# A change to a kernel

A Trainium2 kernel in Tile. Each change is traced through the code before it is run; then its result is given, and at the end why.

## The inputs

From the reference program:

~~~python
D_MODEL = 1024
BATCH = 1
SEQ = 1024
DEPTH = 1
DEC_BATCH = 8
DEC_SEQ = 1
PAST_LEN = 2048
PAGE_SIZE = 128
ATTN_HEADS = 8
KV_HEADS = 2
HEAD_DIM = 64
GQA_GROUP = ATTN_HEADS // KV_HEADS
ATTN_WIDTH = ATTN_HEADS * HEAD_DIM
KV_WIDTH = KV_HEADS * HEAD_DIM
WINDOW = 128
BLOCK = WINDOW
GDN_HEADS = 4
GDN_DK = 128
GDN_DV = 128
GDN_KEY_WIDTH = GDN_HEADS * GDN_DK
GDN_VAL_WIDTH = GDN_HEADS * GDN_DV
GDN_CONV_DIM = 2 * GDN_KEY_WIDTH + GDN_VAL_WIDTH
CONV_W = 4
CHUNK = 64
MIX_WIDTH = ATTN_WIDTH + GDN_VAL_WIDTH
IN_WIDTH = ATTN_WIDTH + 2 * KV_WIDTH + GDN_CONV_DIM + GDN_VAL_WIDTH + 2 * GDN_HEADS
D_FF = 4 * D_MODEL
EPS = 1e-6
kernel_name = 'hymba_swa_sink_alibi_gated_deltanet_step'
_first_inputs = setup_inputs
_narrow_inputs = setup_inputs
~~~

The reference program's inputs, by name, type and shape:

~~~text
x_prompt: float32 [1, 1024, 1024]
x_sample: float32 [8, 1, 1024]
state_conv: float32 [1, 8, 3, 1536]
cache_win_k: float32 [1, 8, 128, 2, 64]
cache_win_v: float32 [1, 8, 128, 2, 64]
state_gdn: float32 [1, 8, 4, 128, 128]
norm_mix_pre: float32 [1, 1024]
w_in: float32 [1, 1024, 2824]
attn_sinks: float32 [1, 8]
conv_w: float32 [1, 4, 1536]
gdn_a_log: float32 [1, 4]
gdn_dt_bias: float32 [1, 4]
gdn_norm: float32 [1, 128]
w_out: float32 [1, 1024, 1024]
norm_mix_post: float32 [1, 1024]
norm_ffn_pre: float32 [1, 1024]
w_up: float32 [1, 1024, 4096]
w_down: float32 [1, 4096, 1024]
norm_ffn_post: float32 [1, 1024]
~~~

## The kernel

This version passes the check below. Parts that the changes do not touch are left out, as marked.

~~~python
import math
from contextlib import ExitStack
import numpy as np
import concourse.bass as bass
import concourse.tile as tile
from concourse import mybir
F32 = mybir.dt.float32
F32R = mybir.dt.float32r
AF = mybir.ActivationFunctionType
ALU = mybir.AluOpType
AX = mybir.AxisListType
PSUM = bass.MemoryType.PSUM
P = 128
DM = 1024
KD = DM // P
L = 1024
NT = L // P
NB = 8
TOK = L + NB
HA = 512
HB = TOK - HA
HJ = HB // 2
NH = 4
NQ = 8
NBH = NB * NH
WIN = 128
DFF = 4096
EPS = 1e-6
QO, KO, VO, GO, ZO, ABO = 0, 512, 640, 768, 2304, 2816
GP = 4
SH = [P, GP, P]
QSC = float(128 ** -0.5)
CST_U, CST_UP, CST_SG, CST_DM, CST_LV = 0, 128, 256, 384, 640
CST_E = CST_LV + 2 * 128
CST_N = CST_E + 256
DEC_N = WIN + 1
def _constants():
    i = np.arange(P)
    c = np.zeros((P, CST_N), np.float32)
    c[:, CST_U:CST_U + P] = (i[:, None] <= i[None, :])
    c[:, CST_UP:CST_UP + P] = (i[None, :] >= i[:, None])
    c[:, CST_SG:CST_SG + P] = np.where(i[None, :] < i[:, None], -1.0, 1.0)
    dist = P + i[:, None] - np.arange(2 * P)[None, :]
    c[:, CST_DM:CST_DM + 2 * P] = np.where((dist >= 0) & (dist <= WIN), -dist, -1e30)
    c[:, CST_E:] = np.eye(16).reshape(256)
    for l in range(2):
        b = 16 << l
        bi, bj = i[:, None] // b, i[None, :] // b
        c[:, CST_LV + l * P:CST_LV + (l + 1) * P] = (bi % 2 == 0) & (bj == bi + 1)
    h = np.arange(64) % 8
    d = (-(128.0 - np.arange(129))[None, :] * 8.0 * (2.0 ** -(h + 1.0))[:, None]).astype(np.float32)
    sel = np.zeros((P, 2, 8), np.float32)
    for p in range(P):
        if p % 32 >= 24:
            sel[p, (p // 32) % 2, p % 32 - 24] = 1.0
    return np.eye(P, dtype=np.float32), c, d, sel.reshape(P, 16)
class _Ev:
    def __init__(self, n=1):
        self.n, self.t = n, 0.0
    def done(self):
        return self.n <= 0
DBG = None
LOG = None
class _Sched:
    def __init__(self):
        self.t = dict(pe=0.0, act=0.0, dve=0.0, pool=0.0, dge=0.0, dma=0.0)
        self.cur = 0.0
        self.chains = []
        self.seq = 0
        self.banks, self.why, self.last = None, None, None
    LAT = dict(pe=100.0, act=110.0, dve=140.0, pool=190.0)
    def op(self, eng, cost, ins=None):
        s = max(self.t[eng], self.cur - 100.0 if eng == "pe" and self.last == "pe" else self.cur)
        self.last = eng
        if LOG is not None:
            LOG.append((getattr(getattr(ins, "ins", ins), "name", None), eng, s, s + cost))
        self.t[eng] = s + cost
        self.cur = s + cost + self.LAT[eng]
    def dma(self, nbytes, n=1):
        s = max(self.t["dge"], self.cur) + 475.0 * n
        self.t["dge"] = s
        e = max(self.t["dma"], s + 650.0) + max(60.0 * n, nbytes / 360.0)
        self.t["dma"] = e
        self.cur = e + 1250.0
    def signal(self, ev):
        ev.n -= 1
        ev.t = max(ev.t, self.cur)
    def spawn(self, gen, prio):
        self.seq += 1
        self.chains.append([prio, self.seq, gen, self.t["pe"], None, 0])
        self.chains.sort(key=lambda c: (c[0], c[1]))
# ... lines 92 to 105 left out
        self.cur, self.last = c[3], None
# ... lines 107 to 161 left out
class _Banks:
    def __init__(self, pool, n):
        self.pool, self.free, self.used = pool, [0.0] * n, []
    def when(self, n):
        return sorted(self.free)[n - 1]
    def take(self, shape, name):
        i = min((i for i in range(len(self.free)) if i not in self.used), key=lambda i: self.free[i])
        self.used.append(i)
        return self.pool.tile(shape, F32, tag=f"ch{i}", name=name)
    def end_step(self, t):
        for i in self.used:
            self.free[i] = t
        self.used = []
class _Slots:
    def __init__(self, n):
        self.free = [(0.0, i) for i in range(n)]
    def ok(self, n=1):
        return lambda: len(self.free) >= n
    def take(self):
        self.free.sort()
        return self.free.pop(0)
    def give(self, i, t):
        self.free.append((t, i))
def _body(ctx, tc, I, C, O):
    nc = tc.nc
    sp = nc.sync
    S = _Sched()
    def n_of(ap):
        n = 1
        for d in ap.shape[1:]:
            n *= d
        return n
    def MM(out, lhsT, rhs, start, stop, cost=None, **kw):
        ins = nc.tensor.matmul(out, lhsT=lhsT, rhs=rhs, start=start, stop=stop, **kw)
        n = n_of(rhs)
        if cost is None:
            cost = max(107.0, n / 2.4) + 3 if rhs.dtype == F32R else max(60.0, n * 4 / 2.4 + 3)
        S.op("pe", cost, ins)
    def TR(out, in_, idn):
        ins = nc.tensor.transpose(out, in_, idn)
        S.op("pe", 109.0, ins)
    def A(out, in_, func=AF.Copy, **kw):
        ins = nc.scalar.activation(out, in_, func, **kw)
        S.op("act", n_of(in_) / 1.2 + 110 + (90 if "accum_out" in kw else 0), ins)
    def _e(eng):
        return nc.vector if eng == "dve" else nc.gpsimd
    def TT(out, a, b, op, eng="dve"):
        ins = _e(eng).tensor_tensor(out=out, in0=a, in1=b, op=op)
        n = n_of(out)
        S.op(eng, n / 0.96 + 70 if eng == "dve" else (170 * n + 460 if op == ALU.pow else 2.2 * n + 60), ins)
    def STT(out, a, s, b, op0, op1):
        ins = nc.vector.scalar_tensor_tensor(out=out, in0=a, scalar=s, in1=b, op0=op0, op1=op1)
        S.op("dve", n_of(out) / 0.96 + 70, ins)
    def TS(out, a, s1, op0, s2=None, op1=None, eng="dve"):
        if op1 is None:
            ins = _e(eng).tensor_scalar(out=out, in0=a, scalar1=s1, scalar2=None, op0=op0)
        else:
            ins = _e(eng).tensor_scalar(out=out, in0=a, scalar1=s1, scalar2=s2, op0=op0, op1=op1)
        S.op(eng, n_of(out) / 0.96 + 80, ins)
    def CP(out, a, eng="dve"):
        ins = _e(eng).tensor_copy(out, a)
        S.op(eng, n_of(out) / 0.96 + 70, ins)
    def RED(out, a, op):
        ins = nc.vector.tensor_reduce(out=out, in_=a, axis=AX.X, op=op)
        S.op("dve", n_of(a) / 0.96 + 70, ins)
    def f32(ap):
        return ap.bitcast(F32)
    def bc(ap, shape):
        return ap.to_broadcast(shape)
    def par(*fs):
        c0 = S.cur
        m = c0
        for f in fs:
            S.cur = c0
            f()
            m = max(m, S.cur)
        S.cur = m
    cp = ctx.enter_context(tc.tile_pool(name="cst", bufs=1))
    ident = cp.tile([P, P], F32, name="ident")
    nhalf = cp.tile([P, 64], F32, name="nhalf")
    ones = cp.tile([P, P], F32, name="ones")
    wp = ctx.enter_context(tc.tile_pool(name="wp", bufs=2))
    hp = ctx.enter_context(tc.tile_pool(name="hp", bufs=1))
    xp = ctx.enter_context(tc.tile_pool(name="xp", bufs=2))
    right = ExitStack()
    mp = right.enter_context(tc.tile_pool(name="mp", bufs=1, side="right"))
    accp = ctx.enter_context(tc.tile_pool(name="accp", bufs=1, space=PSUM))
    chp = ctx.enter_context(tc.tile_pool(name="chp", bufs=1, space=PSUM))
    axp = ctx.enter_context(tc.tile_pool(name="axp", bufs=1, space=PSUM))
    dram = ctx.enter_context(tc.tile_pool(name="x1d", bufs=1, space=bass.MemoryType.DRAM))
    x1d = dram.tile([TOK, DM], F32, name="x1d")
    S.banks = B = _Banks(chp, 3)
    accs = _Slots(4)
    kst = ExitStack()
    kp = kst.enter_context(tc.tile_pool(name="kp", bufs=1))
    at = kst.enter_context(tc.tile_pool(name="at", bufs=1))
    g1 = kst.enter_context(tc.tile_pool(name="g1", bufs=1))
    cst = kp.tile([P, CST_N], F32, name="cst_sb")
    def new_h(g):
        n = HB if g else HA
        return (hp.tile([P, KD, n], F32R, tag=f"h{g}h", name=f"h{g}h"),
                hp.tile([P, KD, n], F32R, tag=f"h{g}l", name=f"h{g}l"))
    def rows(g):
        return [(t, P) for t in range(4 * g, 4 * g + 4)] + ([(8, NB)] if g else [])
    def x_src(t):
        return I["x_prompt"][0, t * P:(t + 1) * P, :] if t < 8 else I["x_sample"][:, 0, :]
    units = []
    wt = {}
    def w_dma(i):
        if i >= len(units):
            return
        srcs, shape, _ = units[i]
        raw = wp.tile([P] + shape, F32, tag="wr", name="wr")
        for sl, src in srcs:
            sp.dma_start(out=raw[sl], in_=src)
        keep = S.cur
        S.cur = S.t["pe"]
        S.dma(P * 4 * shape[0] * shape[1], len(srcs))
        wt[i] = [raw, None, None, S.cur]
        S.cur = keep
    def w_split(i):
        if i >= len(units):
            return
        _, shape, eng = units[i]
        raw = wt[i][0]
        if shape[-1] == 8:
            hi = wp.tile([P, KD, P], F32R, tag="wh", name="wst")
            keep = S.cur
            S.cur = max(S.t["pe"], wt[i][3])
            nc.gpsimd.memset(f32(hi), 0.0)
            S.op("pool", 600)
            CP(hi[:, :, 0:8], raw)
            TT(hi[:, :, 8:16], raw, f32(hi[:, :, 0:8]), ALU.subtract)
            wt[i] = [raw, hi, None, S.cur]
            S.cur = keep
            return
        hi = wp.tile([P] + shape, F32R, tag="wh", name="wh")
        lo = wp.tile([P] + shape, F32R, tag="wl", name="wl")
        keep = S.cur
        S.cur = max(S.t["pe"], wt[i][3])
        A(hi, raw)
        TT(lo, raw, f32(hi), ALU.subtract, eng)
        wt[i] = [raw, hi, lo, S.cur]
        S.cur = keep
    def rsq_a(out, ss, n):
        TS(ss, ss, 1.0 / n, ALU.mult, EPS, ALU.add, eng="pool")
        TT(out, ss, nhalf[:ss.shape[0], :ss.shape[-1]], ALU.pow, "pool")
    def to_h(xn, n, hs, t):
        o = (t % 4) * P if t < 8 else HA
        dh, dl = hs[0][:, :, o:o + n], hs[1][:, :, o:o + n]
        for q in range(2):
            yield 1
            ps = B.take([P, 4, P], "trp")
            for j in range(4):
                TR(ps[:, j, :n], xn[:n, (4 * q + j) * P:(4 * q + j + 1) * P], ident[:n, :n])
            A(dh[:, 4 * q:4 * q + 4, :], ps[:, :, :n])
            TT(dl[:, 4 * q:4 * q + 4, :], ps[:, :, :n], f32(dh[:, 4 * q:4 * q + 4, :]), ALU.subtract)
    ss0 = kp.tile([P, 9], F32, name="ss0")
    rs0 = kp.tile([P, 9], F32, name="rs0")
    def first_norm(t, n, xt, xn, wb, hs, ev, after=None):
        if after is not None:
            yield after
        S.cur = max(S.cur, S.t["pe"] + 2500.0)
# ... lines 325 to 333 left out
    KT = kp.tile([P, TOK], F32, name="KT")
    Vt = kp.tile([P, 8, P], F32, name="Vt")
    VTd = kp.tile([P, NB], F32, name="VTd")
    AB = kp.tile([P, 9, 8], F32, name="AB")
    bet = kp.tile([P, 9, NH], F32, name="bet")
    gg = kp.tile([P, 9, NH], F32, name="gg")
    Gc = kp.tile([P, NT, NH], F32, name="Gc")
    eG = kp.tile([P, NT, NH], F32, name="eG")
    cw = kp.tile([P, 12, 4], F32, name="cw")
    cc = kp.tile([P, 12, 3], F32, name="cc")
    sct = kp.tile([P, 12, 24], F32, name="sct")
    LC = kp.tile([P, 12, 11], F32, name="LC")
    gn = kp.tile([P, 1], F32, name="gn")
    snk = kp.tile([P, NQ], F32, name="snk")
    snk8 = kp.tile([P, NQ], F32, name="snk8")
    dtb = kp.tile([P, NH], F32, name="dtb")
    alg = kp.tile([P, NH], F32, name="alg")
    Sst = [kp.tile([P, P], F32, name=f"S{h}") for h in range(NH)]
# ... lines 352 to 356 left out
    ev_v = [[_Ev() for _ in range(NH)] for _ in range(2)]
# ... lines 358 to 364 left out
    mix = [None, None]
    hs = [None, None]
    xa = mp.tile([P, 4, DM], F32, tag="m0", name="xa")
    xb = mp.tile([P, 4, DM], F32, tag="m1", name="xb")
# ... lines 369 to 376 left out
    nc.scalar.dma_start(out=wb, in_=I["norm_mix_pre"][0:1, :].partition_broadcast(P))
    sp.dma_start(out=ident, in_=C["ident"])
    for t in range(1, 4):
        sp.dma_start(out=xts[t], in_=x_src(t))
    w_in = I["w_in"][0].rearrange("(k p) f -> p k f", p=P)
    cwr = kp.tile([48, P], F32, name="cwr")
    nc.scalar.dma_start(out=cwr, in_=I["conv_w"][0].rearrange("i (u p) -> (i u) p", p=P))
    nc.scalar.dma_start(out=dtb, in_=I["gdn_dt_bias"][0:1, :].partition_broadcast(P))
# ... lines 385 to 390 left out
    def setup_chain():
        S.cur = S.t["pe"] + 4000.0
        A(alg, alg, AF.Exp)
        TS(snk8, snk, 8.0, ALU.mult)
        TS(gn, gn, 0.5, ALU.mult)
        yield 1
        cps = B.take([P, 4, 12], "cps")
        TR(cps.rearrange("p i u -> p (i u)"), cwr, ident[:48, :48])
        TS(cw, cps.rearrange("p i u -> p u i"), 0.5, ALU.mult)
        S.signal(ev_cw)
# ... lines 401 to 421 left out
    def h1_chain():
        yield ev_h[0]
        yield S.t["pe"] + 40000.0
        hs[1] = new_h(1)
        for i, (t, n) in enumerate(rows(1)):
            xt = xts[2 + i % 2]
            sp.dma_start(out=xt[:n], in_=x_src(t))
            yield from first_norm(t, n, xt, xns[2], wb, hs[1], ev_h[1])
        mix[1] = mp.tile([P, 8, HB], F32, tag="m1", name="mix1")
    S.spawn(h1_chain(), 3)
    def acc_take(n):
        return [accs.take() for _ in range(n)]
    def acc_tile(i, name):
        return accp.tile([P, 512], F32, tag=f"acc{i}", name=name)
    exs = _Slots(3)
    def ex_take(name):
        _, i = exs.take()
        return i, g1.tile([P, 3 + HB], F32, tag=f"ext{i}", name=name)
    def gates(g, ps, bank):
# ... lines 441 to 455 left out
        for lo, hi, n in ((0, 4, P), (4, 5, NB)):
# ... lines 457 to 471 left out
        yield
        TS(t1[:, :, 4:8], ey[:, :, 4:8], 1.0, ALU.add)
        TS(t1[:, :, 0:4], ey[:, :, 0:4], 2.0, ALU.add)
        nc.vector.reciprocal(t1, t1)
        S.op("dve", 400)
        CP(bet[:, ts], t1[:, :, 4:8])
        TT(s_, ey[:, :, 0:4], t1[:, :, 0:4], ALU.mult)
        TT(t2, s_, s_, ALU.mult)
        TS(t3, t2, 1.0 / 17, ALU.mult, 1.0 / 15, ALU.add)
        for m in (13, 11, 9, 7, 5, 3, 1):
            TT(t3, t3, t2, ALU.mult)
            TS(t3, t3, 1.0 / m, ALU.add)
        TT(t3, t3, s_, ALU.mult)
        TS(av, av, 0.0, ALU.max)
        STT(t3, t3, 2.0, av, ALU.mult, ALU.add)
        STT(gg[:, ts], t3, -1.0, bc(alg.unsqueeze(1), sh), ALU.mult, ALU.mult)
        exs.give(ei, S.cur)
        yield 1
        gps = B.take([P, GP * NH], "gps")
# ... lines 491 to 496 left out
    kqs, vts = _Slots(3), _Slots(1)
    kq_of, vt_of = {}, {}
    def psv(ps, g):
        m = (HB if g else HA) // len(ps)
        return [(p[:, :m], slice(j * m, (j + 1) * m)) for j, p in enumerate(ps)]
    def conv(kind, h, g, ps, bank):
        u = (4 + h, h, 8 + h)[kind]
        if kind == 0:
# ... lines 505 to 507 left out
            kq_of[g, h] = (i, g1.tile([P, GP, 2, P], F32, tag=f"kq{i}", name="kq"))
        if kind == 2:
# ... lines 510 to 512 left out
            vt_of[g, h] = (i, g1.tile(SH, F32, tag=f"vT{i}", name="vT"))
# ... lines 514 to 522 left out
        c0 = S.cur
        for p, sl in psv(ps, g):
# ... lines 525 to 530 left out
        else:
            CP(LC[:, u, :], ext[:, HA:HA + 11], "pool")
            S.signal(ev_lc)
        dst = vt_of[g, h][1] if kind == 2 else kq_of[g, h][1][:, :, kind, :]
        def win(i):
            return ext[:, i:i + HA].rearrange("p (t f) -> p t f", t=GP)
        TS(dst, win(0), cw[:, u, 0:1], ALU.mult)
        for i in range(1, 4):
            STT(dst, win(i), cw[:, u, i:i + 1], dst, ALU.mult, ALU.add)
        yield
        A(win(0), dst, AF.Tanh)
        yield
        STT(dst, win(0), 1.0, dst, ALU.add, ALU.mult)
# ... lines 544 to 549 left out
        for p, sl in psv(ps, g):
            A(th[:, sl], p, AF.Tanh, scale=0.5)
        yield
        for p, sl in psv(ps, g):
# ... lines 554 to 561 left out
    def lv(l):
        return bc(cst[:, CST_LV + l * P:CST_LV + (l + 1) * P].unsqueeze(1), SH)
    def gt(shape, name, **kw):
        return g1.tile(shape, F32, tag=name, name=name, **kw)
    BS = 16 * P + 16
    TS_ = 8 * BS
    Ad = dram.tile([1, GP * TS_], F32, name="Ad")
    Zd = dram.tile([1, 2 * GP * TS_], F32, name="Zd")
    def dview(base, w, dims):
        return bass.AP(tensor=base.tensor, offset=base.offset + w * GP * TS_, ap=dims)
    full = [[P, P], [TS_, GP], [1, P]]
    blks = [[BS, 32], [P, 16], [1, 16]]
    zt = g1.tile(SH, F32, tag="Am", name="zt")
# ... lines 575 to 580 left out
    def gdn_prep(h, g):
# ... lines 582 to 587 left out
        Fd = gt(SH, "Fd")
        eGr = g1.tile(SH, F32, tag="Y", name="eGr")
        Fu = g1.tile(SH, F32, tag="T", name="Fu")
# ... lines 591 to 598 left out
        def gs(shape, name):
            return g1.tile(shape, F32, tag=f"{name}{gi}", name=name)
        egl, rr, co = gs([P, GP], "egl"), gs([P, GP, 2], "rr"), gs([P, 3, GP], "co")
        W, QK, kd, bv = gs(SH, "W"), gs(SH, "QK"), gs(SH, "kd"), gs(SH, "bv")
        TT(Fu, Fd, bc(up, SH), ALU.mult, "pool")
        CP(egl, eGr[:, :, P - 1], "pool")
        S.cur = S.t["pe"]
        ki, kq = kq_of[g, h]
        yield 2
        kps, qps = B.take(SH, "kps"), B.take(SH, "qps")
        for ps, j in ((kps, 0), (qps, 1)):
            for t in range(GP):
                TR(ps[:, t, :], kq[:, t, j, :], ident)
        A(qps, qps, AF.Square)
        keep = S.cur
        S.cur = S.t["pe"] + 100
        TT(kd, kps, bc(Fd[:, :, P - 1:P], SH), ALU.mult)
        A(kps, kps, AF.Square)
        S.cur = max(S.cur, keep)
        RED(rr[:, :, 1], qps, ALU.add)
        RED(rr[:, :, 0], kps, ALU.add)
        TS(rr[:, :, 0], rr[:, :, 0], EPS, ALU.add)
        TS(rr[:, :, 1], rr[:, :, 1], float(P), ALU.mult, EPS * P, ALU.add)
# ... lines 622 to 624 left out
        bvk, brk2, c1 = (co[:, i, :] for i in range(3))
        osc = rr[:, :, 1]
# ... lines 627 to 631 left out
        for t2 in range(2):
# ... lines 633 to 638 left out
            for t in range(2):
                tt = 2 * t2 + t
                STT(Am[:, tt, :], kkq[:, t, 0, :], brk2[:, tt:tt + 1], Fd[:, tt, :], ALU.mult, ALU.mult)
            TT(QK[:, 2 * t2:2 * t2 + 2, :], kkq[:, :, 1, :], Fu[:, 2 * t2:2 * t2 + 2, :], ALU.mult)
        qd = kq[:, :, 1, :]
        TT(qd, qd, eGr, ALU.mult, "pool")
        S.cur = S.t["dve"]
        yield
        sp.dma_start(out=dview(Ad, 0, full), in_=Am)
        S.dma(262144)
        yield
        Ab = g1.tile([32, 16, 16], F32, tag="Ab", name="Ab")
        sp.dma_start(out=Ab, in_=dview(Ad, 0, blks))
        S.dma(65536)
        yield
        TW = g1.tile([32, 2, 16, 16], F32, tag="Y", name="TW")
# ... lines 655 to 670 left out
        T = gt(SH, "T")
        sp.dma_start(out=T, in_=dview(Zd, 0, full))
        sp.dma_start(out=W, in_=dview(Zd, 1, full))
        S.dma(524288, 2)
        keep = S.cur
        S.cur = S.t["pe"]
        yield ev_v[g][h]
        yield 1
        vi, vT = vt_of[g, h]
        vps = B.take(SH, "vps")
        for t in range(GP):
            TR(vps[:, t, :], vT[:, t, :], ident)
        TT(bv, vps, bc(bvk.unsqueeze(2), SH), ALU.mult)
        vts.give(vi, S.cur)
        S.cur = max(S.cur, keep)
        yield
        for l in range(2):
            yield 1
            yps = B.take(SH, "yps")
            for t in range(GP):
                MM(yps[:, t, :], Am[:, t, :], W[:, t, :], True, True)
            Y = gt(SH, "Y")
# ... lines 693 to 708 left out
        Y6 = g1.tile([64, GP, 64], F32, tag="Y", name="Y6")
# ... lines 710 to 717 left out
    def gdn_scan(h, g):
        yield ev_stage[h, g]
        gi, W, QK, kd, bv, egl, c1, osc = ready[h, g]
        ki, kq = kq_of[g, h]
# ... lines 722 to 724 left out
        for t in range(GP):
# ... lines 726 to 734 left out
            yield 1
            ups = B.take([P, P], "ups")
            MM(ups, W[:, t, :], rp, True, True)
            ut = gt([P, P], "ut")
            CP(ut, ups)
            yield 1
            so = B.take([P, 2, P], "so")
            MM(so[:, 0, :], kd[:, t, :], ut, True, True)
            if not first:
                MM(so[:, 1, :], qd[:, t, :], St, True, False)
            MM(so[:, 1, :], QK[:, t, :], ut, first, True)
            if first:
                CP(St, so[:, 0, :])
            else:
                STT(St, St, egl[:, t:t + 1], so[:, 0, :], ALU.mult, ALU.add)
            nxt = S.cur
            TS(kq[:, t, 0, :], so[:, 1, :], osc[:, t:t + 1], ALU.mult)
            A(so[:, 1, :], so[:, 1, :], AF.Square, scale=osc[:, t:t + 1], accum_out=oss[:, t:t + 1])
            B.end_step(S.cur)
            if t < GP - 1:
# ... lines 755 to 773 left out
    def gdn_all(stage):
        for g in range(2):
            for h in range(NH):
                yield from stage(h, g)
    dmk = cst[:, CST_DM:CST_DM + 2 * P]
    def k_post(g, ps, bank):
        for p, sl in psv(ps, g):
            A(KT[:, g * HA + sl.start:g * HA + sl.stop], p)
        for b in bank:
            accs.give(b, S.cur)
        S.signal(ev_K[g])
        yield
    def v_post(g, ps, bank):
        VT = mix[g][:, 3, :]
        for p, sl in psv(ps, g):
# ... lines 789 to 792 left out
        vps = B.take(SH, "vtp")
# ... lines 794 to 799 left out
    def q_post(c, g, ps, bank):
        if c == 3:
            yield ev_V[g]
        for p, sl in psv(ps, g):
            A(mix[g][:, c, sl], p)
        for b in bank:
            accs.give(b, S.cur)
        S.signal(ev_Q[g][c])
        yield
    def attend(g, c0, t, w):
        lo = 0 if t else P
        kks = (0, 1) if t else (1,)
        qo = (t - 4 * g) * P
        scs = [at.tile([P, 2, 2 * P], F32, tag=f"sc{w}{i}", name="sc") for i in range(2)]
        pTs = [s_.rearrange("p c (k q) -> p (c k q)", k=2).rearrange("p (k c q) -> p k c q", k=2, c=2) for s_ in scs]
        sm = at.tile([P, 2, 3, 2], F32, tag=f"sm{w}", name="sm")
        for i in range(2):
            yield 1
            r = slice(64 * i, 64 * i + 64)
            sps = B.take([P, 2, 2 * P], "sps")
            for c in range(2):
                MM(sps[:, c, lo:], mix[g][r, c0 + c, qo:qo + P], KT[r, (t - 1) * P + lo:(t + 1) * P], True, True)
            for c in range(2):
                STT(scs[i][:, c, lo:], dmk[:, lo:], 8.0 * 2.0 ** -(4 * i + c0 + c + 1), sps[:, c, lo:],
                    ALU.mult, ALU.add)
        for i in range(2):
            hd = slice(4 * i + c0, 4 * i + c0 + 2)
            m, es = sm[:, i, 0, :], sm[:, i, 1, :]
            RED(m, scs[i][:, :, lo:], ALU.max)
            TT(m, m, snk8[:, hd], ALU.max)
            TS(m, m, -0.125, ALU.mult)
            TT(es, snk[:, hd], m, ALU.add)
        yield
        for i in range(2):
            A(sm[:, i, 1, :], sm[:, i, 1, :], AF.Exp)
            for c in range(2):
                A(scs[i][:, c, lo:], scs[i][:, c, lo:], AF.Exp, bias=sm[:, i, 0, c:c + 1], scale=0.125,
                  accum_out=sm[:, i, 2, c:c + 1])
        yield
        den = sm[:, :, 2, :]
        TT(den, den, sm[:, :, 1, :], ALU.add)
        nc.vector.reciprocal(den, den)
        S.op("dve", 100)
        for i in range(2):
            for c in range(2):
                TS(scs[i][:, c, lo:], scs[i][:, c, lo:], sm[:, i, 2, c:c + 1], ALU.mult)
        for i in range(2):
            yield 1
            pps = B.take([P, 2, 2, P], "pps")
            for kk in kks:
                for c in range(2):
                    TR(pps[:, kk, c, :], scs[i][:, c, kk * P:(kk + 1) * P], ident)
            A(pTs[i][:, kks[0]:], pps[:, kks[0]:])
        yield
        o = axp.tile([P, 2, P], F32, tag="ax", name="oa")
        for kk in kks:
            for i in range(2):
                r = slice(64 * i, 64 * i + 64)
                MM(o[r].rearrange("p c q -> p (c q)"), Vt[:, t - 1 + kk, r],
                   pTs[i][:, kk].rearrange("p c q -> p (c q)"), kk == kks[0], kk == 1, cost=230.0)
# ... lines 860 to 863 left out
    def attention(w):
        while at_tasks:
            g, c0, t = at_tasks.pop(0)
            for e in (ev_K[g], ev_V[g], ev_Q[g][c0], ev_Q[g][c0 + 1]):
                if not e.done():
                    yield e
            yield from attend(g, c0, t, w)
# ... lines 871 to 904 left out
    dd = {}
    def carve(names, base, shape):
        n = 1
        for d in shape:
            n *= d
        o = dd["o"]
        dd["o"] = o + n
        ap = base[:, o:o + n]
        if len(shape) == 2:
            ap = ap.rearrange("p (a b) -> p a b", a=shape[0])
        elif len(shape) == 3:
            ap = ap.rearrange("p (a b c) -> p a b c", a=shape[0], b=shape[1])
        return ap
    def decode_alloc():
        dd["S0"] = hp.tile([P, NH, NB, P], F32, tag="h0h", name="S0")
        dd["d"] = hp.tile([P, KD * HA], F32, tag="h0l", name="dec")
        dd["o"] = 0
        d = dd["d"]
        for nm, shp in (("kc", (NB, P)), ("vc", (NB, P)), ("KdT", (NB, WIN + 1)),
                        ("sd", (WIN + 1,)), ("dcs", (WIN + 1,)), ("md", (5,)), ("pdT", (2, 64)), ("nv", (NB, 8)),
                        ("dx", (12, NB)), ("qkn", (2, NBH)), ("dgb", (3, NBH)), ("du", (NBH,)), ("do", (NBH,)),
                        ("dt", (NBH,)), ("dw", (64,))):
            dd[nm] = carve(nm, d, shp)
        dd["Qz"] = d[:, 0:NB * 64].rearrange("p (b r) -> p b r", b=NB)
        sp.dma_start(out=dd["kc"], in_=I["cache_win_k"][0].rearrange("b t k d -> t b (k d)"))
# ... lines 930 to 935 left out
    def decode_attention():
# ... lines 937 to 958 left out
        sdp = B.take([64, WIN + 1], "sdp")
        for b in range(NB):
            MM(sdp, Qz[:, b, :], KdT[:, b, :], b == 0, b == NB - 1)
        sd, md = dd["sd"][0:64], dd["md"][0:64]
        sk = md[:, 4:5]
        TT(sd, sdp, dd["dcs"][0:64], ALU.add)
        yield
        RED(md[:, 0:1], sd, ALU.max)
        STT(md[:, 0:1], sk, 8.0, md[:, 0:1], ALU.mult, ALU.max)
        TS(md[:, 0:1], md[:, 0:1], -0.125, ALU.mult)
        yield
        A(md[:, 1:2], sk, AF.Exp, bias=md[:, 0:1])
        A(sd, sd, AF.Exp, bias=md[:, 0:1], scale=0.125, accum_out=md[:, 2:3])
        yield
        TT(md[:, 3:4], md[:, 1:2], md[:, 2:3], ALU.add)
        nc.vector.reciprocal(md[:, 3:4], md[:, 3:4])
        TS(sd, sd, md[:, 3:4], ALU.mult)
        yield 1
# ... lines 977 to 979 left out
        pdT = dd["pdT"]
# ... lines 981 to 985 left out
        nv = dd["nv"]
# ... lines 987 to 1017 left out
        dps = B.take([P, 2 * NBH], "dps")
# ... lines 1019 to 1049 left out
        S.cur = S.t["dve"] + 60
# ... lines 1051 to 1076 left out
    def proj_cols():
        ks = lambda h: [("k", h), ("q", h), ("v", h), ("z", h)]
        return ks(0) + [("K", 0), ("V", 0), ("Q", 0), ("Q", 1)] + ks(1) + ks(2) + ks(3) + [("Q", 2), ("Q", 3)]
    def unit_cols(kd, h):
        if kd == "Q":
            return [QO + 64 * h, QO + 64 * (4 + h)]
        return [{"k": GO + 512, "q": GO, "v": GO + 1024, "z": ZO, "K": KO, "V": VO}[kd] + (h * P if kd in "kqvz" else 0)]
# ... lines 1084 to 1086 left out
        for kd, h in proj_cols():
# ... lines 1088 to 1091 left out
    U_W = len(units)
    w_out = I["w_out"][0]
    KORD = [4, 0, 1, 5, 6, 7, 2, 3]
# ... lines 1095 to 1107 left out
    U_F = len(units)
    w_up = I["w_up"][0].rearrange("(k p) f -> p k f", p=P)
    w_dn = I["w_down"][0].rearrange("(k p) d -> p k d", p=P)
    NU = DFF // P
# ... lines 1112 to 1119 left out
    def unit_begin():
        i = st["u"]
        st["u"] += 1
        return i
    def fm_unit(g, hv, wh, wl, out, m):
        for k in range(KD):
            for ci, (w, x) in enumerate(((wh, 0), (wh, 1), (wl, 0))):
                for j, p in enumerate(out):
                    MM(p[:, :m], w[:, k, :], hv[x][:, k, j * m:(j + 1) * m],
                       k == 0 and ci == 0, k == KD - 1 and ci == 2)
                yield
    def acc_get(n):
        while len(accs.free) < n:
            yield accs.ok(n)
        got = [accs.take() for _ in range(n)]
        if max(t for t, _ in got) > S.t["pe"]:
            S.why = "acc"
            yield float(max(t for t, _ in got))
        return [i for _, i in got]
    def stream():
        w_dma(0)
        nc.scalar.dma_start(out=cst, in_=C["cst"])
        w_dma(1)
        w_split(0)
        for g in range(2):
# ... lines 1145 to 1148 left out
            if g == 0:
                mix[0] = mp.tile([P, 8, HA], F32, tag="m0", name="mix0")
# ... lines 1151 to 1187 left out
        hy = hp.tile([P, 4, DM], F32, tag="h1h", name="hy")
        hx = hp.tile([P, 4, DM], F32, tag="h1l", name="hx")
        ssA = cp.tile([P, 5, 2], F32, name="ssA")
        ssB = cp.tile([P, 5, 2], F32, name="ssB")
# ... lines 1192 to 1203 left out
        yp = ctx.enter_context(tc.tile_pool(name="yp", bufs=1))
        st["yp"] = yp
        ysB = [yp.tile([P, DM], F32, tag=f"y{i}", name="yB") for i in range(5)]
        nw = [yp.tile([P, DM], F32, tag=f"nw{i}", name="nw") for i in range(2)]
        st["sel"] = yp.tile([P, 16], F32, name="sel")
        sp.dma_start(out=st["sel"], in_=C["sel"])
        for r_, nm in ((0, "norm_mix_post"), (1, "norm_ffn_pre")):
            sp.dma_start(out=nw[r_], in_=I[nm][0:1, :].partition_broadcast(P))
        xrs = [yp.tile([P, DM], F32, tag=f"xr{i}", name="xr") for i in range(2)]
        yield ev_dec
        yield from contract(1, lambda k: mix[1][:, k, :], 8, KORD, ev_mix[1], ysB, ssB, True, nw[0])
        right.close()
        h2[1] = new_h(1)
        post_w_all(1, ysB, ssB, xrs, nw[1], h2[1], ev2[1])
        up_p = ctx.enter_context(tc.tile_pool(name="u2", bufs=1))
        for g in range(2):
# ... lines 1220 to 1223 left out
            u2 = [up_p.tile([P, 4, HB], F32, tag=f"u2_{i}", name=f"u2_{i}") for i in range(8)]
# ... lines 1225 to 1233 left out
                ps = [acc_tile(b, "ups") for b in bank]
# ... lines 1235 to 1239 left out
            ys = [yp.tile([P, DM], F32, tag=f"y{i}", name="yF") for i in range(5 if g else 4)]
            if g == 0:
                nw3 = yp.tile([P, DM], F32, tag="nw0", name="nw3")
                sp.dma_start(out=nw3, in_=I["norm_ffn_post"][0:1, :].partition_broadcast(P))
            xf = [hp.tile([P, 4, DM], F32, tag="h0h", name="xf"), hp.tile([P, 1, DM], F32, tag="h0l", name="xf4")]
# ... lines 1245 to 1250 left out
    def relu2(g, ps, bank, dst, ev):
        rl = st["yp"].tile([P, HB], F32, tag="rl", name="rl", bufs=2)
        for p, sl in psv(ps, g):
            A(rl[:, sl], p, AF.Relu)
        for b in bank:
            accs.give(b, S.cur)
        yield
        n = HB if g else HA
        TT(dst, rl[:, :n], rl[:, :n], ALU.mult, "pool")
        S.signal(ev)
    def contract(g, chunk, nch, order, evs, ys, ss, dec, w):
        seq = [(dh, q) for dh in range(2) for q in range(nch)]
        sp_ = {}
        def split(s_):
# ... lines 1265 to 1268 left out
            xh = xp.tile([P, HA], F32R, tag="xh", name="xh")
            xl = xp.tile([P, HA], F32R, tag="xl", name="xl")
# ... lines 1271 to 1278 left out
        for s_, (dh, q) in enumerate(seq):
# ... lines 1280 to 1282 left out
            if q == 0:
                bank = yield from acc_get(4)
                acc = [acc_tile(b, "acc") for b in bank]
                dps = axp.tile([P, 256], F32, tag="ax", name="dacc") if dec else None
            if dec and j == 0:
                for jj in range(2):
                    if not evs[order[q + jj]].done():
# ... lines 1290 to 1321 left out
    def evac(ps, bank, n, y, ss, i, dh, w):
        c = slice(dh * 512, (dh + 1) * 512)
        TT(y[:n, c], ps[:n, :], w[:n, c], ALU.mult)
        A(ps[:n, :], ps[:n, :], AF.Square, accum_out=ss[:n, i, dh:dh + 1])
        if bank is not None:
            accs.give(bank, S.cur)
        S.signal(ss_ev[id(ss)][i])
        yield
    def dec_evac(dps, y, ss, dh, w):
        dsb = st["yp"].tile([P, 256], F32, tag="dsb", name="dsb")
        CP(dsb, dps)
        yield 1
        ps = B.take([P, 512], "dps2")
        for ch in range(2):
            MM(ps[:NB, 256 * ch:256 * ch + 256], st["sel"][:, 8 * ch:8 * ch + 8], dsb, True, True)
        yield from evac(ps, None, NB, y, ss, 4, dh, w)
    def resid(y, n, ssr, res):
        TT(ssr[:n, 0:1], ssr[:n, 0:1], ssr[:n, 1:2], ALU.add, "pool")
        rsq_a(ssr[:n, 1:2], ssr[:n, 0:1], DM)
        yield
        STT(y[:n], y[:n], ssr[:n, 1:2], res[:n], ALU.mult, ALU.add)
    def post_w(g, i, t, n, y, ss, xr, wpre, h2, ev):
        S.cur = S.t["pe"]
# ... lines 1345 to 1357 left out
    def post_w_all(g, ys, ss, xrs, wpre, h2, ev):
        rs = rows(g)
        evs = [_Ev() for _ in rs]
        def one(i):
            if i >= 2:
                yield evs[i - 2]
            yield from post_w(g, i, *rs[i], ys[i], ss, xrs[i % 2], wpre, h2, ev)
            S.signal(evs[i])
        for i in range(len(rs)):
            S.spawn(one(i), 1)
    def post_f(g, i, t, n, y, ss, xr):
        yield ss_ev[id(ss)][i]
        yield from resid(y, n, ss[:, i, :], xr)
        sp.dma_start(out=O["y_p"][0, t * P:(t + 1) * P, :] if t < 8 else O["y_s"][:, 0, :], in_=y[:n])
    st["mixer"] = 7
    def counted(gen):
        yield from gen
        st["mixer"] -= 1
# ... lines 1376 to 1383 left out
_INS = ['x_prompt', 'x_sample', 'state_conv', 'cache_win_k', 'cache_win_v', 'state_gdn', 'norm_mix_pre', 'w_in',
        'attn_sinks', 'conv_w', 'gdn_a_log', 'gdn_dt_bias', 'gdn_norm', 'w_out', 'norm_mix_post', 'norm_ffn_pre',
        'w_up', 'w_down', 'norm_ffn_post']
_OUTS = [('y_p', (1, L, DM)), ('y_s', (NB, 1, DM)), ('p_conv', (1, 1, 3, 1536)), ('p_cache_k', (1, 1, WIN, 2, 64)),
         ('p_cache_v', (1, 1, WIN, 2, 64)), ('p_gdn', (1, 1, NH, P, P)), ('s_conv', (1, NB, 3, 1536)),
         ('s_cache_k', (1, NB, WIN, 2, 64)), ('s_cache_v', (1, NB, WIN, 2, 64)), ('s_gdn', (1, NB, NH, P, P))]
def kernel(**inputs):
# ... lines 1391 to 1393 left out
    arrays, I, C, O = {}, {}, {}, {}
    for name in _INS:
        a = np.ascontiguousarray(inputs[name])
        arrays["in_" + name] = a
        I[name] = nc.dram_tensor("in_" + name, a.shape, mybir.dt.from_np(a.dtype), kind="ExternalInput").ap()
    for name, a in zip(("ident", "cst", "dec", "sel"), _constants()):
        arrays["c_" + name] = a
        C[name] = nc.dram_tensor("c_" + name, a.shape, F32, kind="ExternalInput").ap()
    for name, shape in _OUTS:
        O[name] = nc.dram_tensor("out_" + name, shape, F32, kind="ExternalOutput").ap()
# ... lines 1404 to 1409 left out
~~~

## The check

Each version is built for the chip and then run in the instruction-level simulator with its race detector on. The run must end, and the outputs must be finite and agree with the reference within bounds. A version can fail by a data race, a semaphore race, a deadlock, NaN or inf, wrong values, a read of memory that it has not written, or a refusal by the build. The simulator fills memory that was never written with NaN and refuses most reads of bytes that still belong to an earlier tile. Tile gives a tile its slot at its first write; tiles of one tag take their slots in the order in which the code first writes them, while other ready work may be reordered; a deadlock over slots is found when the kernel is built. The race detector takes semaphore waits and drains, with what follows from them, as order. Queue order serves between TensorE's matmuls and transposes, except in the row-tile case below; on another engine it does not order a compute instruction's write after an earlier compute instruction's read, whatever the distance. It also counts as data races, when nothing orders them, two engines on one PSUM bank and 32-partition quadrant, reads included; two matmuls from different row tiles of one tiling mode into one bank and quadrant; and two Pool instructions in which different Q7 cores both read or both write the same 16 partitions, the cores being counted from each operand's start partition. A wait on an engine's compute instruction covers its earlier compute instructions. Most reads of SBUF or PSUM bytes last written under another tensor's name are refused, padding included.

## Change 1, to the kernel above

~~~diff
--- before.py
+++ after.py
@@ -32,8 +32,9 @@
 QSC = float(128 ** -0.5)
 CST_U, CST_UP, CST_SG, CST_DM, CST_LV = 0, 128, 256, 384, 640
 CST_E = CST_LV + 2 * 128
-CST_N = CST_E + 256
-DEC_N = WIN + 1
+CST_Q = CST_E + 256
+CST_N = CST_Q + 20
+DEC_N = WIN + 3
 def _constants():
     i = np.arange(P)
     c = np.zeros((P, CST_N), np.float32)
@@ -42,13 +43,20 @@
     c[:, CST_SG:CST_SG + P] = np.where(i[None, :] < i[:, None], -1.0, 1.0)
     dist = P + i[:, None] - np.arange(2 * P)[None, :]
     c[:, CST_DM:CST_DM + 2 * P] = np.where((dist >= 0) & (dist <= WIN), -dist, -1e30)
-    c[:, CST_E:] = np.eye(16).reshape(256)
+    c[:, CST_E:CST_E + 256] = np.eye(16).reshape(256)
+    slope = 2.0 ** -np.arange(1, 9)
+    c[:, CST_Q:CST_Q + 8] = -slope
+    c[:64, CST_Q + 8:CST_Q + 12] = 0.125 / slope[:4]
+    c[64:, CST_Q + 8:CST_Q + 12] = 0.125 / slope[4:]
+    c[:, CST_Q + 12:CST_Q + 20] = 1.0 / slope
     for l in range(2):
         b = 16 << l
         bi, bj = i[:, None] // b, i[None, :] // b
         c[:, CST_LV + l * P:CST_LV + (l + 1) * P] = (bi % 2 == 0) & (bj == bi + 1)
-    h = np.arange(64) % 8
-    d = (-(128.0 - np.arange(129))[None, :] * 8.0 * (2.0 ** -(h + 1.0))[:, None]).astype(np.float32)
+    d = np.zeros((64, DEC_N), np.float32)
+    d[:, :WIN + 1] = -(128.0 - np.arange(129))
+    d[:, WIN + 1] = slope[np.arange(64) % 8]
+    d[:, WIN + 2] = 1.0 / d[:, WIN + 1]
     sel = np.zeros((P, 2, 8), np.float32)
     for p in range(P):
         if p % 32 >= 24:
@@ -168,6 +176,8 @@
         i = min((i for i in range(len(self.free)) if i not in self.used), key=lambda i: self.free[i])
         self.used.append(i)
         return self.pool.tile(shape, F32, tag=f"ch{i}", name=name)
+    def tile(self, i, shape, name):
+        return self.pool.tile(shape, F32, tag=f"ch{i}", name=name)
     def end_step(self, t):
         for i in self.used:
             self.free[i] = t
@@ -213,12 +223,20 @@
         ins = nc.vector.scalar_tensor_tensor(out=out, in0=a, scalar=s, in1=b, op0=op0, op1=op1)
         S.op("dve", n_of(out) / 0.96 + 70, ins)
     def TS(out, a, s1, op0, s2=None, op1=None, eng="dve"):
+        if op1 is None and eng == "pool":
+            s2, op1 = 1.0, ALU.mult
         if op1 is None:
             ins = _e(eng).tensor_scalar(out=out, in0=a, scalar1=s1, scalar2=None, op0=op0)
         else:
             ins = _e(eng).tensor_scalar(out=out, in0=a, scalar1=s1, scalar2=s2, op0=op0, op1=op1)
         S.op(eng, n_of(out) / 0.96 + 80, ins)
+    def TTR(out, a, b, op0, init, op1, acc):
+        ins = nc.vector.tensor_tensor_reduce(out=out, in0=a, in1=b, scale=1.0, scalar=init, op0=op0, op1=op1,
+                                             accum_out=acc)
+        S.op("dve", n_of(out) / 0.96 + 130, ins)
     def CP(out, a, eng="dve"):
+        if eng == "pool":
+            return TS(out, a, 1.0, ALU.mult, eng="pool")
         ins = _e(eng).tensor_copy(out, a)
         S.op(eng, n_of(out) / 0.96 + 70, ins)
     def RED(out, a, op):
@@ -247,10 +265,9 @@
     mp = right.enter_context(tc.tile_pool(name="mp", bufs=1, side="right"))
     accp = ctx.enter_context(tc.tile_pool(name="accp", bufs=1, space=PSUM))
     chp = ctx.enter_context(tc.tile_pool(name="chp", bufs=1, space=PSUM))
-    axp = ctx.enter_context(tc.tile_pool(name="axp", bufs=1, space=PSUM))
     dram = ctx.enter_context(tc.tile_pool(name="x1d", bufs=1, space=bass.MemoryType.DRAM))
     x1d = dram.tile([TOK, DM], F32, name="x1d")
-    S.banks = B = _Banks(chp, 3)
+    S.banks = B = _Banks(chp, 4)
     accs = _Slots(4)
     kst = ExitStack()
     kp = kst.enter_context(tc.tile_pool(name="kp", bufs=1))
@@ -345,7 +362,9 @@
     LC = kp.tile([P, 12, 11], F32, name="LC")
     gn = kp.tile([P, 1], F32, name="gn")
     snk = kp.tile([P, NQ], F32, name="snk")
-    snk8 = kp.tile([P, NQ], F32, name="snk8")
+    snkr = kp.tile([P, NQ], F32, name="snkr")
+    nslp = cst[:, CST_Q:CST_Q + NQ]
+    qsc = cst[:, CST_Q + NQ:CST_Q + NQ + 4]
     dtb = kp.tile([P, NH], F32, name="dtb")
     alg = kp.tile([P, NH], F32, name="alg")
     Sst = [kp.tile([P, P], F32, name=f"S{h}") for h in range(NH)]
@@ -378,6 +397,7 @@
     sp.dma_start(out=ident, in_=C["ident"])
     for t in range(1, 4):
         sp.dma_start(out=xts[t], in_=x_src(t))
+    nc.scalar.dma_start(out=cst, in_=C["cst"])
     w_in = I["w_in"][0].rearrange("(k p) f -> p k f", p=P)
     cwr = kp.tile([48, P], F32, name="cwr")
     nc.scalar.dma_start(out=cwr, in_=I["conv_w"][0].rearrange("i (u p) -> (i u) p", p=P))
@@ -391,7 +411,7 @@
     def setup_chain():
         S.cur = S.t["pe"] + 4000.0
         A(alg, alg, AF.Exp)
-        TS(snk8, snk, 8.0, ALU.mult)
+        TT(snkr, snk, cst[:, CST_Q + NQ + 4:CST_Q + 2 * NQ + 4], ALU.mult)
         TS(gn, gn, 0.5, ALU.mult)
         yield 1
         cps = B.take([P, 4, 12], "cps")
@@ -474,13 +494,16 @@
         TS(t1[:, :, 0:4], ey[:, :, 0:4], 2.0, ALU.add)
         nc.vector.reciprocal(t1, t1)
         S.op("dve", 400)
+        yield
         CP(bet[:, ts], t1[:, :, 4:8])
         TT(s_, ey[:, :, 0:4], t1[:, :, 0:4], ALU.mult)
         TT(t2, s_, s_, ALU.mult)
         TS(t3, t2, 1.0 / 17, ALU.mult, 1.0 / 15, ALU.add)
         for m in (13, 11, 9, 7, 5, 3, 1):
+            yield
             TT(t3, t3, t2, ALU.mult)
             TS(t3, t3, 1.0 / m, ALU.add)
+        yield
         TT(t3, t3, s_, ALU.mult)
         TS(av, av, 0.0, ALU.max)
         STT(t3, t3, 2.0, av, ALU.mult, ALU.add)
@@ -534,7 +557,8 @@
         dst = vt_of[g, h][1] if kind == 2 else kq_of[g, h][1][:, :, kind, :]
         def win(i):
             return ext[:, i:i + HA].rearrange("p (t f) -> p t f", t=GP)
-        TS(dst, win(0), cw[:, u, 0:1], ALU.mult)
+        A(dst, win(0), scale=cw[:, u, 0:1])
+        yield
         for i in range(1, 4):
             STT(dst, win(i), cw[:, u, i:i + 1], dst, ALU.mult, ALU.add)
         yield
@@ -612,7 +636,8 @@
         A(qps, qps, AF.Square)
         keep = S.cur
         S.cur = S.t["pe"] + 100
-        TT(kd, kps, bc(Fd[:, :, P - 1:P], SH), ALU.mult)
+        for t in range(GP):
+            A(kd[:, t, :], kps[:, t, :], scale=Fd[:, t, P - 1:P])
         A(kps, kps, AF.Square)
         S.cur = max(S.cur, keep)
         RED(rr[:, :, 1], qps, ALU.add)
@@ -642,10 +667,22 @@
             TT(QK[:, 2 * t2:2 * t2 + 2, :], kkq[:, :, 1, :], Fu[:, 2 * t2:2 * t2 + 2, :], ALU.mult)
         qd = kq[:, :, 1, :]
         TT(qd, qd, eGr, ALU.mult, "pool")
-        S.cur = S.t["dve"]
+        S.cur = S.t["dve"] + 140
         yield
         sp.dma_start(out=dview(Ad, 0, full), in_=Am)
         S.dma(262144)
+        keep = S.cur
+        S.cur = S.t["pe"]
+        yield ev_v[g][h]
+        yield 1
+        vi, vT = vt_of[g, h]
+        vps = B.take(SH, "vps")
+        for t in range(GP):
+            TR(vps[:, t, :], vT[:, t, :], ident)
+        for t in range(GP):
+            A(bv[:, t, :], vps[:, t, :], scale=bvk[:, t:t + 1])
+        vts.give(vi, S.cur)
+        S.cur = max(S.cur, keep)
         yield
         Ab = g1.tile([32, 16, 16], F32, tag="Ab", name="Ab")
         sp.dma_start(out=Ab, in_=dview(Ad, 0, blks))
@@ -672,17 +709,6 @@
         sp.dma_start(out=T, in_=dview(Zd, 0, full))
         sp.dma_start(out=W, in_=dview(Zd, 1, full))
         S.dma(524288, 2)
-        keep = S.cur
-        S.cur = S.t["pe"]
-        yield ev_v[g][h]
-        yield 1
-        vi, vT = vt_of[g, h]
-        vps = B.take(SH, "vps")
-        for t in range(GP):
-            TR(vps[:, t, :], vT[:, t, :], ident)
-        TT(bv, vps, bc(bvk.unsqueeze(2), SH), ALU.mult)
-        vts.give(vi, S.cur)
-        S.cur = max(S.cur, keep)
         yield
         for l in range(2):
             yield 1
@@ -736,7 +762,7 @@
             ups = B.take([P, P], "ups")
             MM(ups, W[:, t, :], rp, True, True)
             ut = gt([P, P], "ut")
-            CP(ut, ups)
+            A(ut, ups)
             yield 1
             so = B.take([P, 2, P], "so")
             MM(so[:, 0, :], kd[:, t, :], ut, True, True)
@@ -748,7 +774,7 @@
             else:
                 STT(St, St, egl[:, t:t + 1], so[:, 0, :], ALU.mult, ALU.add)
             nxt = S.cur
-            TS(kq[:, t, 0, :], so[:, 1, :], osc[:, t:t + 1], ALU.mult)
+            A(kq[:, t, 0, :], so[:, 1, :], scale=osc[:, t:t + 1])
             A(so[:, 1, :], so[:, 1, :], AF.Square, scale=osc[:, t:t + 1], accum_out=oss[:, t:t + 1])
             B.end_step(S.cur)
             if t < GP - 1:
@@ -801,7 +827,7 @@
         if c == 3:
             yield ev_V[g]
         for p, sl in psv(ps, g):
-            A(mix[g][:, c, sl], p)
+            A(mix[g][:, c, sl], p, scale=qsc[:, c:c + 1])
         for b in bank:
             accs.give(b, S.cur)
         S.signal(ev_Q[g][c])
@@ -820,21 +846,20 @@
             for c in range(2):
                 MM(sps[:, c, lo:], mix[g][r, c0 + c, qo:qo + P], KT[r, (t - 1) * P + lo:(t + 1) * P], True, True)
             for c in range(2):
-                STT(scs[i][:, c, lo:], dmk[:, lo:], 8.0 * 2.0 ** -(4 * i + c0 + c + 1), sps[:, c, lo:],
-                    ALU.mult, ALU.add)
+                h = 4 * i + c0 + c
+                TTR(scs[i][:, c, lo:], sps[:, c, lo:], dmk[:, lo:], ALU.add, snkr[:, h:h + 1], ALU.max,
+                    sm[:, i, 0, c:c + 1])
+        hv = [slice(4 * i + c0, 4 * i + c0 + 2) for i in range(2)]
+        m = sm[:, :, 0, :]
+        sk, ns = (a_.rearrange("p (i c) -> p i c", i=2)[:, :, c0:c0 + 2] for a_ in (snk, nslp))
+        TT(m, m, ns, ALU.mult)
+        TT(sm[:, :, 1, :], sk, m, ALU.add)
+        yield
+        A(sm[:, :, 1, :], sm[:, :, 1, :], AF.Exp)
         for i in range(2):
-            hd = slice(4 * i + c0, 4 * i + c0 + 2)
-            m, es = sm[:, i, 0, :], sm[:, i, 1, :]
-            RED(m, scs[i][:, :, lo:], ALU.max)
-            TT(m, m, snk8[:, hd], ALU.max)
-            TS(m, m, -0.125, ALU.mult)
-            TT(es, snk[:, hd], m, ALU.add)
-        yield
-        for i in range(2):
-            A(sm[:, i, 1, :], sm[:, i, 1, :], AF.Exp)
             for c in range(2):
-                A(scs[i][:, c, lo:], scs[i][:, c, lo:], AF.Exp, bias=sm[:, i, 0, c:c + 1], scale=0.125,
-                  accum_out=sm[:, i, 2, c:c + 1])
+                A(scs[i][:, c, lo:], scs[i][:, c, lo:], AF.Exp, bias=sm[:, i, 0, c:c + 1],
+                  scale=2.0 ** -(4 * i + c0 + c + 1), accum_out=sm[:, i, 2, c:c + 1])
         yield
         den = sm[:, :, 2, :]
         TT(den, den, sm[:, :, 1, :], ALU.add)
@@ -842,7 +867,8 @@
         S.op("dve", 100)
         for i in range(2):
             for c in range(2):
-                TS(scs[i][:, c, lo:], scs[i][:, c, lo:], sm[:, i, 2, c:c + 1], ALU.mult)
+                TS(scs[i][:, c, lo:], scs[i][:, c, lo:], sm[:, i, 2, c:c + 1], ALU.mult,
+                   eng="pool" if c else "dve")
         for i in range(2):
             yield 1
             pps = B.take([P, 2, 2, P], "pps")
@@ -850,8 +876,8 @@
                 for c in range(2):
                     TR(pps[:, kk, c, :], scs[i][:, c, kk * P:(kk + 1) * P], ident)
             A(pTs[i][:, kks[0]:], pps[:, kks[0]:])
-        yield
-        o = axp.tile([P, 2, P], F32, tag="ax", name="oa")
+        yield 1
+        o = B.take([P, 2, P], "oa")
         for kk in kks:
             for i in range(2):
                 r = slice(64 * i, 64 * i + 64)
@@ -921,7 +947,7 @@
         dd["o"] = 0
         d = dd["d"]
         for nm, shp in (("kc", (NB, P)), ("vc", (NB, P)), ("KdT", (NB, WIN + 1)),
-                        ("sd", (WIN + 1,)), ("dcs", (WIN + 1,)), ("md", (5,)), ("pdT", (2, 64)), ("nv", (NB, 8)),
+                        ("sd", (WIN + 1,)), ("dcs", (DEC_N,)), ("md", (5,)), ("pdT", (2, 64)), ("nv", (NB, 8)),
                         ("dx", (12, NB)), ("qkn", (2, NBH)), ("dgb", (3, NBH)), ("du", (NBH,)), ("do", (NBH,)),
                         ("dt", (NBH,)), ("dw", (64,))):
             dd[nm] = carve(nm, d, shp)
@@ -961,14 +987,14 @@
             MM(sdp, Qz[:, b, :], KdT[:, b, :], b == 0, b == NB - 1)
         sd, md = dd["sd"][0:64], dd["md"][0:64]
         sk = md[:, 4:5]
-        TT(sd, sdp, dd["dcs"][0:64], ALU.add)
-        yield
-        RED(md[:, 0:1], sd, ALU.max)
-        STT(md[:, 0:1], sk, 8.0, md[:, 0:1], ALU.mult, ALU.max)
-        TS(md[:, 0:1], md[:, 0:1], -0.125, ALU.mult)
+        dcs = dd["dcs"][0:64]
+        slp = dcs[:, WIN + 1:WIN + 2]
+        TT(md[:, 3:4], sk, dcs[:, WIN + 2:WIN + 3], ALU.mult)
+        TTR(sd, sdp, dcs[:, 0:WIN + 1], ALU.add, md[:, 3:4], ALU.max, md[:, 0:1])
+        STT(md[:, 0:1], md[:, 0:1], -1.0, slp, ALU.mult, ALU.mult)
         yield
         A(md[:, 1:2], sk, AF.Exp, bias=md[:, 0:1])
-        A(sd, sd, AF.Exp, bias=md[:, 0:1], scale=0.125, accum_out=md[:, 2:3])
+        A(sd, sd, AF.Exp, bias=md[:, 0:1], scale=slp, accum_out=md[:, 2:3])
         yield
         TT(md[:, 3:4], md[:, 1:2], md[:, 2:3], ALU.add)
         nc.vector.reciprocal(md[:, 3:4], md[:, 3:4])
@@ -1138,7 +1164,6 @@
         return [i for _, i in got]
     def stream():
         w_dma(0)
-        nc.scalar.dma_start(out=cst, in_=C["cst"])
         w_dma(1)
         w_split(0)
         for g in range(2):
@@ -1211,6 +1236,7 @@
             sp.dma_start(out=nw[r_], in_=I[nm][0:1, :].partition_broadcast(P))
         xrs = [yp.tile([P, DM], F32, tag=f"xr{i}", name="xr") for i in range(2)]
         yield ev_dec
+        B.free.pop()
         yield from contract(1, lambda k: mix[1][:, k, :], 8, KORD, ev_mix[1], ysB, ssB, True, nw[0])
         right.close()
         h2[1] = new_h(1)
@@ -1283,7 +1309,7 @@
             if q == 0:
                 bank = yield from acc_get(4)
                 acc = [acc_tile(b, "acc") for b in bank]
-                dps = axp.tile([P, 256], F32, tag="ax", name="dacc") if dec else None
+                dps = B.tile(3, [P, 256], "dacc") if dec else None
             if dec and j == 0:
                 for jj in range(2):
                     if not evs[order[q + jj]].done():
~~~

### Trace

1. The hunks in order.
 - Constants: `CST_Q` adds 20 columns to `cst`. `dec` goes from 64 x 129 to 64 x 131 (distances, slope, 1/slope).
 - `_Banks.tile(i, ...)` names tag `ch{i}` directly.
 - `TS` and `CP` on Pool become two-op `tensor_scalar`. `TTR` is new.
 - `axp` goes; `_Banks(chp, 4)`.
 - `snkr` replaces `snk8`; `nslp` and `qsc` are views of `cst`.
 - The `cst` DMA moves from `stream` to the setup code.
 - `setup_chain` computes `snkr`; `gates` gets yields; the first tap of `conv` goes to ACT.
 - `gdn_prep`: `kd` and `bv` go to ACT, and the `vps` block moves earlier. `gdn_scan`: `ut` and the `osc` scaling go to ACT.
 - `q_post` scales Q. `attend` uses `TTR`, one Exp over both halves, a Pool scaling, and `oa` from `B`.
 - Decode: wider `dcs`, `TTR`, new scaling.
 - `stream`: `B.free.pop()`; `contract`: `dacc` through `B.tile(3, ...)`.

2. Constant columns. `CST_E` = 640 + 256 = 896, `CST_Q` = 1152, `CST_N` = 1172. `c[:, CST_E:CST_E + 256]` takes the 256 eye values, where the old open slice would have met 276 columns. `nslp` is 1152..1159, `qsc` 1160..1163, and 1/slope is 1164..1171, matching `cst[:, CST_Q + NQ + 4:CST_Q + 2 * NQ + 4]`. Each is filled on all 128 rows; `qsc` is filled by halves. The data of `cst` grow by 80 bytes per partition, and `snkr` has the size of `snk8`.

3. Is `cst` written before its first read? `nc.scalar.dma_start(out=cst, in_=C["cst"])` now stands in the setup code above `def setup_chain`, so the `snkr` product is traced after it. The readers in `gdn_prep`, `attend` and `q_post` are chains traced later still. The views are taken before the DMA but only name bytes. The removed line in `stream` was the one other write printed.

4. Prompt attention arithmetic. Unit Q c puts head c on rows 0-63 and head 4+c on rows 64-127 (`unit_cols`). `qsc` there holds 0.125/slope[c] and 0.125/slope[4+c]. The score is therefore 0.125·qk/slope - dist. `TTR` takes its maximum starting from `snkr` = sink/slope. `TT(m, m, ns, ALU.mult)` gives -slope·max. The Exp scale `2.0 ** -(4 * i + c0 + c + 1)` is slope of head h, so the exponent is 0.125·qk - slope·dist - slope·max, as softmax wants. The sink term is `snk + m`, consistent. Slopes are powers of two, so the prescaling is exact apart from exponents. A masked entry, -1e30 times slope 2^-8, is still about -4e27, whose Exp is 0.

5. Shapes in `attend`. `sm` is [P, 2, 3, 2]; `m` is [P, 2, 2]. `snk` and `nslp` become [P, 2, 4], sliced at `c0:c0 + 2` to [P, 2, 2]. For c0=2, i=1 the heads are 6 and 7, equal to `4 * i + c0 + c`. For t=0, lo=128 and every operation uses `lo:`, so the never-written left half of `sc` stays unread. `accum_out` fills each of the four columns of row 0 before `TT(m, ...)`. The variable `hv` is unused.

6. Operand legality. `TTR` has one PSUM input, `sps`, and `dmk` from SBUF, which respects the limit of one PSUM tensor input per Vector instruction. Its start value is a [P, 1] fp32 pointer. Whether the builder accepts a pointer there cannot be seen; nothing printed refuses it. The Pool `TS` touches `scs` and `sm`, both SBUF; the printed Pool copies, `egl` from `eGr` and `LC` from `ext`, are SBUF too. The new ACTIVATE scales are [P, 1] pointers or floats, and the Trainium skill gives a scale as an immediate or per-partition pointer. PSUM is read by ACT, which is allowed.

7. Pool scaling beside DVE scaling: for c=0 DVE writes `scs[i][:, 0, lo:]`, for c=1 Pool writes `scs[i][:, 1, lo:]`. The bytes are disjoint. The four `TR` read both, and Tile tracks each writer. The operands of this Pool scaling all start at partition 0, so in it each core keeps to its own 16 partitions.

8. PSUM budget. 4 acc tags + 4 ch tags = 8 banks; formerly 4 + 3 + 1. No overflow.

9. `oa` in the shared banks: could another chain take its bank before its readers are traced? `yield 1` precedes the take and the matmuls follow with no printed yield. The evacuation lies in lines 860 to 863, left out. The printed lines show no crossing of a step. The accumulation over kk uses 64-partition halves, i=0 in quadrants 0-1 and i=1 in quadrants 2-3, so each `start` clears its own quadrants only.

10. `dacc` in tag `ch3`. While `free` has length 4, `take` may choose 3. At `yield ev_dec` followed by `B.free.pop()`, index 3 leaves the list, so later takes use 0..2 only. Two questions follow. Can `used` still hold 3, making `self.free[i] = t` fail? `used` belongs to one step and is emptied by `end_step`; the step calling it is in a left-out part, but the pop comes directly after a yield with no take before it. Can a `take` return 3 while `dacc` lives? Not after the pop. The first use is in `contract(1, ..., True, ...)`, the next printed line. An FFN `contract` with dec also runs after it, with the list still at 3.

11. Could an old `ch3` tile be read after `dacc` is first written in code order, a slot cycle? Printed users such as `trp`, `cps`, `kps`, `sdp`, `ups`, `so`, `pps` and `dps2` read their bank in the step that takes it; the remainder of some is left out. Two `dacc` tiles in succession share a one-buffer tag, as they shared `ax`; the intervening `CP(dsb, dps)` is a spawned reader whose placement did not move. `when(n)` sees n up to 2 in print, against 3 entries.

12. The moved `vps` block. `bvk` is a view of `co`, filled above (partly left out), and its view is taken at `bvk, brk2, c1 = ...`, before the move target. `yield ev_v[g][h]` moves with it, so `vT` is complete. Does waiting earlier close a cycle? `v` of head h needs the single `vts` slot, which the previous head's `vts.give(vi, S.cur)` now returns earlier. The stream produces k, q, v of a head in order and does not need this head's solve before v. The round trip through `Ad` keeps its order: the store of `Am` precedes the load of `Ab`, and `vps` touches neither. Removing the block before `for l in range(2)` leaves the loads of `T` and `W` with Tile's own waits.

13. In-place work on one engine: `A(kd[:, t, :], kps[:, t, :], ...)` then `A(kps, kps, AF.Square)`; in `gdn_scan` the copy from `so[:, 1, :]` then Square in place. Each is a write after a read on ACT, which queue order does not cover. Tile records WAR on each access and supplies the wait; neither stands in a critical section. DVE's read of `so[:, 0, :]` shares the bank with ACT; Tile serializes two engines on one bank within a tensor.

14. Yields in `conv` and `gates`. `ext`, `kq` and `vT` slots are held across the new yield. In `gates` the temporaries live until `exs.give(ei, S.cur)`, after the last `STT`. No signal is printed ahead of its writes.

15. Decode. The carve sums 1024+1024+1032+129+131+5+128+64+96+64+96+32·3+64 = 3953 of 4096 floats. `dcs[:, 0:129]` matches `sd`. `md[:, 3:4]` holds sink/slope, then `TTR` and the `STT` leave -max·slope in `md[:, 0:1]`, and the Exp scale is `slp`. Sample columns of Q pass through the same `qsc`, so scales agree; row r carries head r % 8. `md[:, 3:4]` is rewritten only after `TTR` read it, with Tile's wait. The load of `C["dec"]` is left out; source and carve are both 131 wide.

16. Weighing. No fault follows from the printed lines. The riskiest new access is `dacc` in `ch3` beside the rotating banks, closed by `B.free.pop()` ahead of the only dec users. Left over are the builder's view of the pointer start value in `TTR` and the hidden evacuation of `oa`. The forecast is that the version will pass.

Verdict before the run: it passes the check (chance of passing: 80 in 100).

### Result

The version passed the check.

## Why change 1 passed

A near version read memory that it had not written, or went out of bounds:

~~~text
RuntimeError: Attempt to read data for sbuf tensor cst_sb_93 (id: 9) accessed memory that's uninitialized
~~~

From that version to this one:

~~~diff
--- before.py
+++ after.py
@@ -398,4 +398,5 @@
     for t in range(1, 4):
         sp.dma_start(out=xts[t], in_=x_src(t))
+    nc.scalar.dma_start(out=cst, in_=C["cst"])
     w_in = I["w_in"][0].rearrange("(k p) f -> p k f", p=P)
     cwr = kp.tile([48, P], F32, name="cwr")
@@ -1164,5 +1165,4 @@
     def stream():
         w_dma(0)
-        nc.scalar.dma_start(out=cst, in_=C["cst"])
         w_dma(1)
         w_split(0)
~~~

The easiest break was the first read of `cst`. The change makes `setup_chain` compute `TT(snkr, snk, cst[:, CST_Q + NQ + 4:CST_Q + 2 * NQ + 4], ALU.mult)`, where the earlier line, `TS(snk8, snk, 8.0, ALU.mult)`, read no constant from `cst`. In this version `nc.scalar.dma_start(out=cst, in_=C["cst"])` stands in the setup code above `def setup_chain`, so the write is traced before any chain can read, and Tile makes the read wait for it.

The near version differs only in that line: it left the DMA inside `stream`, after `w_dma(0)`. Its message names `cst_sb_93` as uninitialized memory that was read. The reader is not named; likely it is the `snkr` product, traced before `stream` reached its DMA. A read traced before the write has no earlier writer to wait for, so Tile adds no wait for it.

The deciding rule is the check's: most reads of memory that the version has not written are refused, and the message is that refusal. In the kernel before the change the late DMA served because the printed line of `setup_chain` did not touch `cst`.

On a chip. No chip run of this version is shown, and a pass in the simulator leaves that open.

The trace in hindsight. The forecast was right. Step 3 decided it: it placed the DMA above `def setup_chain`, though step 16 ranked `dacc` as riskier.

Step 5 is false in "every operation uses `lo:`" and "the never-written left half of `sc` stays unread". `TR` slices by `kk`, and for t=0 `pTs[i][:, 1:]` is flat elements 256 to 511, that is all of c=1. So c=1's left half is written by the copy and then read by the matmul; the order is sound.

Step 10 says the `end_step` caller "is in a left-out part"; `gdn_scan` prints `B.end_step(S.cur)`. Its FFN `contract` with dec, and step 9's evacuation of `oa`, rest on left-out lines.

The pass settles that the builder takes the pointer start value in `TTR`.

To carry over. When a setup computation newly reads a constant tile, check that the tile's load is traced before that computation, not inside a generator that may run later.
